# A change to a kernel

A Trainium2 kernel in raw Bass. Each change is traced through the code before it is run; then its result is given, and at the end why.

## The inputs

From the reference program:

~~~python
D_MODEL = 2048
BATCH = 1
SEQ = 512
DEPTH = 2
GRID_W = 64
HEAD_DIM = 128
A_HEADS = 8
A_KV_HEADS = 2
B_HEADS = 4
B_Q_LORA = 512
B_KV_LORA = 256
B_NOPE = 128
B_ROPE = 64
B_V = 128
C_HEADS = 4
WIN_ROWS = 8
WIN_COLS = 16
D_MIX = A_HEADS * HEAD_DIM + B_HEADS * B_V + C_HEADS * HEAD_DIM
Q_BLOCK = 128
ROPE_THETA = 10000.0
NORM_EPS = 1e-6
IN_SPLITS = (
    A_HEADS * HEAD_DIM,
    A_KV_HEADS * HEAD_DIM,
    A_KV_HEADS * HEAD_DIM,
    A_HEADS * HEAD_DIM,
    B_Q_LORA,
    B_KV_LORA,
    B_ROPE,
    B_HEADS * B_V,
    C_HEADS * HEAD_DIM,
    C_HEADS * HEAD_DIM,
    C_HEADS * HEAD_DIM,
    C_HEADS * HEAD_DIM,
)
D_IN = sum(IN_SPLITS)
D_MIX_2 = D_MODEL
EPS = 1e-6
SWA_HEAD_DIM = 64
SWA_HEADS = D_MIX_2 // 2 // SWA_HEAD_DIM
SWA_KV_HEADS = 4
SWA_GROUP = SWA_HEADS // SWA_KV_HEADS
SWA_WIDTH = SWA_HEADS * SWA_HEAD_DIM
SWA_KV_WIDTH = SWA_KV_HEADS * SWA_HEAD_DIM
WINDOW = 128
ROT_DIM = SWA_HEAD_DIM // 4
ROPE_THETA_2 = 500000.0
SG_GROUPS = 8
def setup_inputs(seed=0):
    out = dict(first_inputs(seed))
    for name, value in second_inputs(seed + 1).items():
        if name != "x":
            out[name + "_2"] = value
    return out
def setup_inputs(seed=0):
    import zlib
    import numpy as np
    out = dict(_drawn_inputs(seed))
    spreads = {}
    factors = {'b_mod_2': 4.894,
     'g_post_2': 4.7,
     'swa_sinks_2': 37.338,
     'sg_b_2': 4.845,
     'sg_ln_g_2': 8.0,
     'sg_ln_b_2': 47.18,
     'gla_b_gate_2': 6.691,
     'gla_norm_g_2': 5.774}
    for name, (base, spread) in spreads.items():
        noise = np.random.default_rng([zlib.crc32(name.encode()), seed]).standard_normal(out[name].shape)
        drawn = base * np.exp(spread * noise) if base else spread * noise
        out[name] = __import__('jax').numpy.asarray(drawn.astype(out[name].dtype))
    for name, factor in factors.items():
        out[name] = (out[name] * factor).astype(out[name].dtype)
    return out
~~~

## The kernel

This version passes the check below. Parts that the changes do not touch are left out, as marked.

~~~python
from contextlib import ExitStack
import numpy as np
import concourse.bass as bass
from concourse import mybir
F32 = mybir.dt.float32
F32R = mybir.dt.float32r
I32 = mybir.dt.int32
ALU = mybir.AluOpType
ACT = mybir.ActivationFunctionType
AX = mybir.AxisListType
P = 128
SEQ = 512
TT = SEQ // P
DM = 2048
KC = DM // P
PW = 512
ND = KC // 2
RS, RH = 2, 4
NOUT = DM // PW
NIN, NIN2 = 12, 11
NINS = NIN, NIN2
# ... lines 22 to 24 left out
A_H, A_KV, B_H, C_H = 8, 2, 4, 4
B_Q, B_KV, B_NOPE, B_ROPE, B_V = 512, 256, 128, 64, 128
GRID_W = 64
DIN1 = 5952
# ... lines 29 to 35 stand in the diff
RPB_R, RPB_C = 15, 31
RPB_P = 2 * GRID_W - 1
GM = 14
MASKED = -1e30
# ... lines 40 to 44 left out
LEVELS = 6
# ... lines 46 to 48 left out
class Count:
    def __init__(self, sem, per, credit=0):
        self.sem, self.per, self.credit = sem, per, credit
        self.made = 0
    def at(self, blk, l, n):
        return l * self.per[blk] + (self.credit + n + (2 * self.per[0] if blk else 0))
    def next(self):
        self.made += 1
        return self.sem
    def now(self, blk, l):
        return self.at(blk, l, self.made)
def tables():
    t = np.arange(SEQ)
    row, col = t // GRID_W, t % GRID_W
    def axial(width):
        n = width // 2
        inv = (np.float32(1.0) / (np.float32(10000.0) ** (np.arange(0, n, 2, dtype=np.float32) / np.float32(n)))).astype(np.float32)
        cs, sn = [], []
# ... lines 67 to 101 left out
def build(nc, io, only_first=False):
    with ExitStack() as ctx:
# ... lines 104 to 108 left out
        def sb(name, shape, dt=F32, at=None):
            size = int(np.prod(shape[1:])) * 4
            offset = place[0] if at is None else at
            t = nc.alloc_sbuf_tensor_at(name, shape, dt, offset=offset, align_bytes=4)
            if at is None:
                sb_at[name] = offset
                place[0] += size
                assert place[0] <= base + arena_bytes, (name, place[0] - base)
            return t
# ... lines 118 to 121 left out
        Y = sb("Y", [P, TT, DM])
# ... lines 123 to 129 left out
        junk = sb("junk", [P, PW])
        macc = sb("macc", [P, PW])
        mrow = sb("mrow", [1, PW])
# ... lines 133 to 138 stand in the diff
        ones = sb("ones", [P, 2])
        ss = sb("ss", [P, 64])
        rs = sb("rs", [P, 64])
# ... lines 142 to 145 left out
        ri = sb("ri", [P, 4, 2])
# ... lines 147 to 163 left out
        PP, ZQ, ZT, ZK, ZV = 0, 4096, 8192, 10240, 12288
        def view(first, *shape, of=zone):
            size = int(np.prod(shape))
            names = "abcd"[:len(shape)]
            v = of[:, first:first + size]
            if len(shape) == 1:
                return v
            return v.rearrange(f"p ({' '.join(names)}) -> p {' '.join(names)}",
                               **{n: s for n, s in zip(names, shape)})
        xs = view(0, TT, DM)
        probs = view(PP, 4, SEQ)
        probsT = view(PP + 2048, 4, SEQ)
        tanh_tmp = view(ZT, 2, PW)
        rpb_pad = view(ZV, RPB_P)
        bank = [ctx.enter_context(nc.psum_tensor(f"bank{i}", [P, 512], F32)) for i in range(8)]
        LIN, JOB, OUTB, SCORE, TURN = bank[0:4], bank[0:2], bank[2:4], bank[4:6], bank[6:8]
# ... lines 180 to 184 left out
        SIDE = bank[4:6]
        rpb_dram = nc.dram_tensor("rpb_pad", (2 * C_H * RPB_R, RPB_P), F32, kind="Internal").ap()
        g_dram = nc.dram_tensor("rpb_tiles", (2, P, C_H, GM, GRID_W), F32, kind="Internal").ap()
        mod_dram = nc.dram_tensor("mod_rows", (2, 3 * DM), F32, kind="Internal").ap()
        x_dram = io["out"].rearrange("o (t p) d -> p (o t) d", p=P)
        x_in = io["x"].rearrange("o (t p) d -> p (o t) d", p=P)
        def sem(name):
            return ctx.enter_context(nc.semaphore(name))
        def count(name, per1, per2=None, credit=0):
            return Count(sem(name), (per1, per1 if per2 is None else per2), credit)
        boot_dma = sem("boot_dma")
        boot_rpb = sem("boot_rpb")
        boot_x = [sem(f"boot_x{t}") for t in range(TT)]
        boot_pool = sem("boot_pool")
        boot_pe = sem("boot_pe")
# ... lines 200 to 207 left out
        lin_free = [count(f"lin_free{t}", NP, NP2, credit=1) for t in range(TT)]
        xp_done = count("xp_done", 2 * KC)
        xp_hi = count("xp_hi", 2 * KC)
        xp_free = count("xp_free", 2 * KC, credit=4)
        J1, J2 = 46, 29
        job_done = count("job_done", J1, J2)
        job_ev = count("job_ev", J1, J2, credit=2)
        score_done = count("score_done", UNITS, PAIRS)
        max_done = count("max_done", UNITS, 2 * PAIRS)
        exp_done = count("exp_done", UNITS, PAIRS, credit=2)
        turn_done = count("turn_done", UNITS, PAIRS, credit=4)
        pt_done = count("pt_done", UNITS, PAIRS, credit=2)
        pv_done = count("pv_done", UNITS, PAIRS, credit=4)
# ... lines 221 to 229 stand in the diff
        g_in = count("g_in", 16 * 2, 0)
        S_READY, LA_READY, SG_READY, QC_READY, Y_READY = 8, 9, 10, 11, 13
        XNEW2 = 14
# ... lines 233 to 257 left out
        x_saved = count("x_saved", 16 * TT)
# ... lines 259 to 261 left out
        mod_ev = count("mod_ev", NIN, 0, credit=1)
        mod_row = count("mod_row", 16 * NIN, 0, credit=1)
        dve_link = count("dve_link", DVE_LINKS1, DVE_LINKS2)
# ... lines 265 to 302 left out
        def turn_job(srcs, width, dst, scale=1.0):
            return ("turn", srcs, width, dst, scale)
        def mm_job(groups, n, dst, scale=1.0):
# ... lines 306 to 366 left out
        J_CG, J_GATE, J_SGT, J_SG = 11, 12, 14, 16
# ... lines 368 to 370 left out
        def _(sp):
            def double(blk, l, p, j, w, col, width=PW):
                sp.wait_ge(lo_done.sem, lo_done.at(blk, l, p * ND + j + 1 - RS))
                apart(sp)
                src = w[bass.ds(l, 1), 2 * j * P:(2 * j + 2) * P, bass.ds(col, width)]
                sp.dma_start(stage[:, j % RS, :, 0:width], src.rearrange("o (a p) n -> p (o a) n", p=P))\
                  .then_inc(w_landed[j % RS].sem, 16)
            def in_panel(l, p, col, width=PW):
                for j in range(ND):
                    double(0, l, p, j, io["w_in"], col, width)
            def out_panel(blk, l, p, w, first=0, last=ND):
                for j in range(first, last):
# ... lines 383 to 392 stand in the diff
                sp.dma_start(rows[KC:KC + 4, :], io["b_q_norm"][bass.ds(l, 1), :].rearrange("o (k p) -> (o k) p", p=P))\
                  .then_inc(small_in.sem, 16)
                sp.dma_start(rows[KC + 4:KC + 6, :], io["b_kv_norm"][bass.ds(l, 1), :].rearrange("o (k p) -> (o k) p", p=P))\
                  .then_inc(small_in.sem, 16)
                with sp.Fori(0, 2) as p:
                    in_panel(l, p, C_Q0 + p * PW)
# ... lines 399 to 412 left out
                for n, name in enumerate(("a_q_norm", "a_k_norm")):
                    src = io[name][bass.ds(l, 1), :]
                    sp.dma_start(view(PP + 2560 + n * HD, HD), src.broadcast_to([P, HD])).then_inc(a_in.sem, 16)
# ... lines 416 to 451 left out
            with sp.Fori(0, 2) as l:
# ... lines 453 to 500 left out
                sp.wait_ge(x_saved.sem, x_saved.at(1, l, 16 * TT))
                apart(sp)
                sp.dma_start(xs, x_dram).then_inc(end_in.sem, 16)
                with sp.Fori(NIN2 + 1, NP2) as p:
                    out_panel(1, l, p, io["w_out_2"])
            sp.wait_ge(x_saved.sem, x_saved.at(1, 2, 16 * TT))
            apart(sp)
        @block.tensor
        def _(pe):
            def panel(blk, l, p, width=PW, src=None, n0=0, row=None, between=None):
# ... lines 511 to 513 left out
                for j in range(ND):
                    pe.wait_ge(lo_done.sem, lo_done.at(blk, l, p * ND + j + 1))
                    for a in range(2):
                        k = 2 * j + a
                        hi_w, lo_w = whi[:, j % RH, a, 0:width], wlo[:, j % RH, a, 0:width]
                        if src is not None:
                            pe.wait_ge(xp_free.sem, xp_free.at(blk, l, n0 + k + 1))
                            if k + 4 < KC:
                                turns(blk, l, n0, k + 4, src)
                        for t in range(TT):
                            if k == 0:
                                pe.wait_ge(lin_free[t].sem, lin_free[t].at(blk, l, p))
# ... lines 526 to 532 left out
                    if j < ND - 1:
                        mm.then_inc(w_used.sem, 1)
                    if j == 0 and row is not None:
                        mod_row_sum(l, row)
                    if between:
                        between(j)
# ... lines 539 to 544 stand in the diff
                for t in range(TT):
                    tr = pe.transpose(XP[k % 4][:, tok(t)], src[:, t, tok(k)], ident[:, :])
                tr.then_inc(xp_done.sem, 1)
            def job(blk, l, n, jb):
                kind, parts, width, dst, scale = jb
                pe.wait_ge(job_ev.sem, job_ev.at(blk, l, n + 1 - 2))
                apart(pe)
                if kind == "turn":
                    for t, src in enumerate(parts):
# ... lines 554 to 595 left out
            def mod_row_sum(l, p):
                pe.wait_ge(mod_used.sem, mod_used.at(0, l, (p + 1) * KC))
                pe.wait_ge(mod_ev.sem, mod_ev.at(0, l, p))
                pe.matmul(MSUM[0:1, :], ones[:, 0:1], macc[:, :], start=True, stop=True).then_inc(mod_sum.sem, 1)
            def banks_free(l, panels, blk=0):
                for t in range(TT):
                    pe.wait_ge(lin_free[t].sem, lin_free[t].at(blk, l, panels))
            pe.sem_inc(w_used.sem, w_used.credit)
            pe.sem_inc(mod_sum.sem, mod_sum.credit)
            pe.sem_inc(lin_done.sem, lin_done.credit)
            pe.sem_inc(turn_done.sem, turn_done.credit)
# ... lines 607 to 620 stand in the diff
                banks_free(l, 4)
                pe.wait_ge(mod_ev.sem, mod_ev.at(0, l, 3))
                for n, jb in enumerate(JOBS_C):
                    job(0, l, BR_C["j0"] + n, jb)
# ... lines 625 to 627 left out
                with pe.Fori(4, 8) as p:
# ... lines 629 to 631 left out
                pe.wait_ge(mod_ev.sem, mod_ev.at(0, l, 7))
                pe.wait_ge(prep.sem, prep.at(0, l, A_READY + 1))
# ... lines 634 to 645 left out
                pe.wait_ge(mod_ev.sem, mod_ev.at(0, l, 9))
                pe.wait_ge(prep.sem, prep.at(0, l, BTM_READY + 1))
# ... lines 648 to 656 left out
                pe.wait_ge(prep.sem, prep.at(0, l, QPE_READY + 1))
# ... lines 658 to 728 left out
            def level_turns(l, g, level, t):
# ... lines 730 to 734 left out
                for w in range(2):
                    for hp in range(2):
                        src = qk_g[:, t, w, tok(hp)] if level == LEVELS else qke[:, s % 2, t % 2, w, tok(hp)]
# ... lines 738 to 842 left out
            with pe.Fori(0, 2) as l:
# ... lines 844 to 852 left out
                pe.wait_ge(prep.sem, prep.at(1, l, S_READY + 1))
# ... lines 854 to 866 left out
        def _(act):
            def split_hi(blk, l, p, j, width=PW):
                act.wait_ge(w_landed[j % RS].sem, w_landed[j % RS].at(blk, l, 16 * (p * (ND // RS) + j // RS + 1)))
# ... lines 870 to 873 left out
            def panel(blk, l, p, take, width=PW, after=True, next_width=PW, between=None, turned=None, row=None):
                if turned:
                    for k in range(2 * LEAD):
                        turned(k)
                for j in range(LEAD, ND):
                    split_hi(blk, l, p, j, width)
                    if turned:
                        turned(2 * j)
                        turned(2 * j + 1)
                    if between:
                        between(j)
                if after:
                    for j in range(LEAD):
                        split_hi(blk, l, p + 1, j, next_width)
                if row is not None:
                    mod_row_out(l, row)
                if take:
# ... lines 891 to 899 stand in the diff
                    for t in (0, 2):
                        act.wait_ge(lin_done.sem, lin_done.at(1, l, p * TT + t + 1))
                        act.activation(by_pairs(q_s[:, t, panel_of * PW:(panel_of + 1) * PW]),
                                       LIN[t][:, :].rearrange("p (g r d) -> p g r d", g=2, r=4), ACT.Copy)\
                           .then_inc(lin_free[t].sem, 1)
                return go
            def take_tanh(blk=0):
                def go(l, p):
                    for t in range(TT):
# ... lines 909 to 915 stand in the diff
                act.wait_ge(mod_sum.sem, mod_sum.at(0, l, p + 1))
                act.wait_ge(mod_row.sem, mod_row.at(0, l, 16 * p))
                act.activation(mrow[:, :], MSUM[0:1, :], ACT.Copy).then_inc(mod_ev.sem, 1)
                act.wait_ge(mod_ev.sem, mod_ev.at(0, l, p + 1))
                act.dma_start(mod_dram[bass.ds(l, 1), bass.ds(p * PW, PW)], mrow[:, :]).then_inc(mod_row.sem, 16)
            def in_panel(l, p, take, **kw):
                panel(0, l, p, take, **kw)
# ... lines 923 to 930 stand in the diff
            def turned_hi(blk, l, n0, scale):
                def go(k):
# ... lines 933 to 938 stand in the diff
                    act.wait_ge(xp_done.sem, xp_done.at(1, l, k + 1))
                    act.wait_ge(xp_free.sem, xp_free.at(1, l, k + 1 - 2))
                    act.activation(turn_tmp[:, k % 2, :], XP[k % 4][:, :], ACT.Identity, scale=cols[:, k:k + 1],
                                   bias=cols[:, KC + k:KC + k + 1]).then_inc(xp_hi.sem, 1)
# ... lines 943 to 955 left out
            def take_turn(blk, l, br, i):
# ... lines 957 to 960 left out
                act.activation(probsT[:, u % 4, 0:w], TURN[u % 2][:, 0:w], ACT.Copy).then_inc(pt_done.sem, 1)
# ... lines 962 to 968 left out
            def pair_exp(l, i):
                w = P * len(keys_of(i % 4))
                act.wait_ge(turn_done.sem, turn_done.at(1, l, i + 1 - 3))
                for e in range(2):
                    act.wait_ge(max_done.sem, max_done.at(1, l, 2 * i + e + 1))
                    ins = act.activation(probs_p[:, i % 3, e, SINK - w:SINK + 1], PAIR_SCORE[i % 2][e][:, SINK - w:SINK + 1],
                                         ACT.Exp, bias=nmx[:, i % 4, e:e + 1], scale=-1.0,
                                         accum_out=sums_s[:, i % 4, e:e + 1])
                ins.then_inc(exp_done.sem, 1)
            def pair_turned(l, i):
# ... lines 979 to 981 left out
                act.activation(probsT_p[:, i % 4, 0:w], PAIR_TURN[:, 0:w], ACT.Copy).then_inc(pt_done.sem, 1)
# ... lines 983 to 988 left out
            def out_panel(blk, l, p, after, turned=None, row=None):
                panel(blk, l, p, None, after=after, turned=turned, row=row)
                for t in range(TT):
                    act.wait_ge(sq_done.sem, sq_done.at(blk, l, TT + (p - NINS[blk]) * TT + t - 1))
                    act.wait_ge(lin_done.sem, lin_done.at(blk, l, p * TT + t + 1))
                    act.activation((mprod, junk)[t % 2][:, :], LIN[t][:, :], ACT.Square,
                                   accum_out=ss[:, bass.ds(TT + t * NOUT + p - NINS[blk], 1)]).then_inc(sq_done.sem, 1)
            act.sem_inc(exp_done.sem, exp_done.credit)
            act.sem_inc(mod_ev.sem, mod_ev.credit)
            act.sem_inc(ajob_ev.sem, ajob_ev.credit)
            act.sem_inc(mod_row.sem, mod_row.credit)
# ... lines 1000 to 1011 stand in the diff
                attention(0, l, BR_C)
                with act.Fori(4, 6) as p:
                    in_panel(l, p, take_copy(lambda t, p: zone[:, bass.ds(ZQ + t * 1024 + (p - 4) * PW, PW)]), row=p - 1)
                in_panel(l, 6, take_copy(lambda t, p: kv_a[:, t, :]), row=5)
                in_panel(l, 7, take_tanh(), row=6)
                in_panel(l, 8, take_tanh())
                attention(0, l, BR_A)
                in_panel(l, 9, take_copy(lambda t, p: cq_b[:, t, :]), next_width=B_CKV_W)
                in_panel(l, 10, take_copy(lambda t, p: ckv_b[:, t, :], B_CKV_W), width=B_CKV_W, row=7)
# ... lines 1021 to 1029 left out
                def go(j):
                    if j == 5:
                        act.wait_ge(angles_done.sem, angles_done.at(1, l, 1))
                        act.activation(rot[:, 1, :, :], rtmp[:, 2, :, :], ACT.Sin).then_inc(rot_done.sem, 1)
                        act.activation(rot[:, 0, :, :], rtmp[:, 3, :, :], ACT.Sin).then_inc(rot_done.sem, 1)
                return go
            def gelu_between(l):
                def go(j):
                    if j not in (2, 3, 4, 5):
                        return
                    x = u_g if j < 4 else v_g
                    if j == 2:
                        for t in range(TT):
                            act.wait_ge(lin_free[t].sem, lin_free[t].at(1, l, 9))
                    act.wait_ge(gelu_dve.sem, gelu_dve.at(1, l, j - 2))
                    if j % 2 == 0:
                        act.activation(gelu_tmp, x.rearrange("p t n -> p (t n)"), ACT.Square).then_inc(gelu_act.sem, 1)
                    else:
                        act.activation(gelu_tmp, gelu_tmp, ACT.Tanh, scale=GELU_B).then_inc(gelu_act.sem, 1)
                return go
            def take_decays(l, n, dst):
                act.wait_ge(ajob_done.sem, ajob_done.at(1, l, n + 1))
                act.activation(dst, OUTB[n % 2][:, 0:512], ACT.Exp).then_inc(ajob_ev.sem, 1)
            def rank_high(l):
                def go(j):
                    if j == 3:
                        act.wait_ge(cg_in.sem, cg_in.at(1, l, 16))
                        act.activation(cgw_hl[:, :, 0, :], cgw[:, :, :], ACT.Copy).then_inc(cg_hi.sem, 1)
                return go
            def soft_between(l):
                def go(j):
                    if j == ND - 1:
                        act.wait_ge(soft_dve.sem, soft_dve.at(1, l, 1))
                        act.activation(soft, soft, ACT.Exp).then_inc(soft_act.sem, 1)
                        act.wait_ge(soft_act.sem, soft_act.at(1, l, 1))
                        act.activation(soft, soft, ACT.Ln, bias=1.0).then_inc(soft_act.sem, 1)
# ... lines 1066 to 1088 left out
            with act.Fori(0, 2) as l:
# ... lines 1090 to 1110 left out
                high = turned_hi(1, l, KC, 0.5)
# ... lines 1112 to 1125 left out
        def _(dve):
            def split_lo(blk, l, p, j, width=PW):
                c = p * ND + j
                dve.wait_ge(hi_done.sem, hi_done.at(blk, l, c + 1))
                used, n = ring_free(p, j)
                dve.wait_ge(used.sem, used.at(blk, l, n))
                dve.tensor_tensor(wlo[:, j % RH, :, 0:width], stage[:, j % RS, :, 0:width],
                                  whi[:, j % RH, :, 0:width].bitcast(F32), ALU.subtract).then_inc(lo_done.sem, 1)
            def mod_pair(l, q, i):
                for k in (2 * i, 2 * i + 1):
# ... lines 1136 to 1142 left out
                    else:
                        dve.wait_ge(mod_used.sem, mod_used.at(0, l, m))
                        apart(dve)
                        dve.scalar_tensor_tensor(out=macc[:, :], in0=wmod[:, k % 2, :], scalar=csil[:, k:k + 1],
                                                 in1=macc[:, :], op0=ALU.mult, op1=ALU.add).then_inc(mod_used.sem, 1)
            def panel(blk, l, p, take, width=PW, after=True, next_width=PW, between=None, turned=None, mod=None):
# ... lines 1149 to 1151 left out
                for j in range(LEAD, ND):
# ... lines 1153 to 1158 left out
                    if mod is not None:
                        mod_pair(l, mod, j - LEAD)
                for j in range(LEAD):
                    if after:
                        split_lo(blk, l, p + 1, j, next_width)
                    if mod is not None:
                        mod_pair(l, mod, ND - LEAD + j)
                if take:
                    take(l, p)
            def take_copy(dst, width=PW, blk=0):
# ... lines 1169 to 1175 stand in the diff
                    for t in (1, 3):
                        dve.wait_ge(lin_done.sem, lin_done.at(1, l, p * TT + t + 1))
                        dve.tensor_copy(by_pairs(q_s[:, t, panel_of * PW:(panel_of + 1) * PW]),
                                        LIN[t][:, :].rearrange("p (g r d) -> p g r d", g=2, r=4)).then_inc(lin_free[t].sem, 1)
                return go
            def take_gate(ycol, n, blk=0):
                def go(l, p):
                    for t in range(TT):
                        dve.wait_ge(tanh_done.sem, tanh_done.at(blk, l, n(p) * TT + t + 1))
                        dve.scalar_tensor_tensor(out=Y[:, t, bass.ds(ycol(p), PW)], in0=tanh_tmp[:, t % 2, :], scalar=1.0,
                                                 in1=LIN[t][:, :], op0=ALU.add, op1=ALU.mult)\
                           .then_inc(lin_free[t].sem, 1)
                return go
            def rsqrt(blk, l, n, width):
                v, y, a = (nv[:, i, 0:n] for i in range(3))
                dve.wait_ge(dve_link.sem, dve_link.now(blk, l))
                dve.tensor_scalar(v, ss[:, 0:n], 1.0 / width, EPS, ALU.mult, ALU.add).then_inc(dve_link.next(), 1)
                dve.wait_ge(dve_link.sem, dve_link.now(blk, l))
                dve.tensor_scalar(a.bitcast(I32), v.bitcast(I32), 1, None, ALU.logical_shift_right).then_inc(dve_link.next(), 1)
                dve.wait_ge(dve_link.sem, dve_link.now(blk, l))
                dve.tensor_scalar(y.bitcast(I32), a.bitcast(I32), -1, 0x5F3759DF, ALU.mult, ALU.add).then_inc(dve_link.next(), 1)
                for i in range(3):
                    dve.wait_ge(dve_link.sem, dve_link.now(blk, l))
                    dve.tensor_tensor(a, y, y, ALU.mult).then_inc(dve_link.next(), 1)
                    dve.wait_ge(dve_link.sem, dve_link.now(blk, l))
                    dve.scalar_tensor_tensor(out=a, in0=a, scalar=-0.5, in1=v, op0=ALU.mult, op1=ALU.mult).then_inc(dve_link.next(), 1)
                    dve.wait_ge(dve_link.sem, dve_link.now(blk, l))
                    out = rs[:, 0:n] if i == 2 else y
                    dve.scalar_tensor_tensor(out=out, in0=a, scalar=1.5, in1=y, op0=ALU.add, op1=ALU.mult).then_inc(dve_link.next(), 1)
                dve.wait_ge(dve_link.sem, dve_link.now(blk, l))
            def normalise(blk, l):
                for t in range(TT):
                    dve.wait_ge(sq_done.sem, sq_done.at(blk, l, t + 1))
                rsqrt(blk, l, TT, DM)
                for cols_ in (slice(0, DM // 2), slice(DM // 2, DM)):
                    for t in range(TT):
                        dve.tensor_scalar(xs[:, t, cols_], Y[:, t, cols_], rs[:, t:t + 1], None, ALU.mult)\
                           .then_inc(prep.sem, 1)
            def turned_lo(blk, l, n0, scale):
                def go(k):
                    dve.wait_ge(xp_hi.sem, xp_hi.at(blk, l, n0 + k + 1))
                    s = scale if isinstance(scale, float) else scale[:, k:k + 1]
                    dve.scalar_tensor_tensor(out=act_lo[:, k, :], in0=XP[k % 4][:, :], scalar=s,
                                             in1=act_hi[:, k, :].bitcast(F32), op0=ALU.mult, op1=ALU.subtract)\
                       .then_inc(xp_free.sem, 1)
                return go
            def turned_mod(l):
                def go(k):
                    dve.wait_ge(xp_hi.sem, xp_hi.at(1, l, k + 1))
                    dve.tensor_copy(act_hi[:, k, :], turn_tmp[:, k % 2, :]).then_inc(dve_link.next(), 1)
                    dve.wait_ge(dve_link.sem, dve_link.now(1, l))
                    dve.tensor_tensor(act_lo[:, k, :], turn_tmp[:, k % 2, :], act_hi[:, k, :].bitcast(F32), ALU.subtract)\
                       .then_inc(xp_free.sem, 1)
                return go
            def take_job(blk, l, n, jb):
                kind, parts, width, dst, scale = jb
                dve.wait_ge(job_done.sem, job_done.at(blk, l, n + 1))
                if kind == "turn":
                    src = JOB[n % 2][0:width, 0:sum(s.shape[0] for s in parts)]
                else:
                    src = JOB[n % 2][:, 0:width]
                if isinstance(scale, float) and scale == 1.0:
                    dve.tensor_copy(dst, src).then_inc(job_ev.sem, 1)
                else:
                    dve.tensor_scalar(dst, src, scale, None, ALU.mult).then_inc(job_ev.sem, 1)
            def row_max(blk, l, br, i):
# ... lines 1242 to 1245 left out
                if br["name"] == "C":
                    bias = g_c[:, h, 6 - 2 * t:14 - 2 * t, :].rearrange("p m k -> p (m k)")
                    apart(dve)
                    dve.tensor_tensor_reduce(s, s, bias, 1.0, 3.0e38, ALU.add, ALU.min, nm).then_inc(max_done.sem, 1)
# ... lines 1250 to 1254 left out
                    dve.tensor_reduce(nm, s, AX.X, ALU.max, negate=True).then_inc(max_done.sem, 1)
            def finish(blk, l, br, i):
                u = br["first"] + i
# ... lines 1258 to 1264 stand in the diff
                                         op0=ALU.mult, op1=ALU.mult).then_inc(fin_done.sem, 1)
            def attention(blk, l, br, early=None):
                n = 4 * br["heads"]
# ... lines 1268 to 1274 left out
            def out_panel(blk, l, p, after, between=None, turned=None, mod=None):
                panel(blk, l, p, None, after=after, between=between, turned=turned, mod=mod)
                for t in range(TT):
# ... lines 1278 to 1287 stand in the diff
            def rope(blk, l, x, t1, t2, cos, sin, half):
                dve.tensor_tensor(t1, x, cos, ALU.mult).then_inc(dve_link.next(), 1)
                for s in range(2):
# ... lines 1291 to 1294 left out
                return dve.tensor_tensor(x, t1, t2, ALU.add)
# ... lines 1296 to 1299 left out
            def a_sums(l, t):
                nh = A_H + A_KV
                sq = view(PP, nh, HD)
                if t == 0:
                    for i in range(TT):
                        dve.wait_ge(lin_free[i].sem, lin_free[i].at(0, l, 7))
# ... lines 1306 to 1310 left out
                dve.tensor_reduce(ss[:, t * nh:(t + 1) * nh], sq, AX.X, ALU.add).then_inc(dve_link.next(), 1)
# ... lines 1312 to 1332 left out
                def go(j):
                    if j < 6:
                        a_sums(l, j - 2)
                    elif j == 6:
                        rsqrt(0, l, TT * (A_H + A_KV), HD)
                        dve.tensor_scalar(rsq[:, :, :], rs[:, 0:40].rearrange("p (t h) -> p t h", t=TT)[:, :, 0:A_H],
                                          SC_A, None, ALU.mult).then_inc(dve_link.next(), 1)
                    else:
                        a_rope(l, 0)
                return go
            def a_between2(l):
                def go(j):
                    if j < 5:
                        a_rope(l, j - 1)
                return go
            def b_between(l):
                junk = view(ZT + 1024, PW)
                def go(j):
                    if j == 2:
                        for t in range(TT):
                            dve.wait_ge(lin_free[t].sem, lin_free[t].at(0, l, 11))
                        for t in range(TT):
                            for x, o in ((cq_b[:, t, :], 0), (ckv_b[:, t, 0:B_KV], TT)):
                                dve.tensor_tensor_reduce(junk[:, 0:x.shape[-1]], x, x, float(B_Q // x.shape[-1]), 0.0,
                                                         ALU.mult, ALU.add, ss[:, o + t:o + t + 1]).then_inc(dve_link.next(), 1)
# ... lines 1358 to 1360 left out
                    elif j == 4:
                        for t in range(TT):
                            dve.tensor_scalar(cq_b[:, t, :], cq_b[:, t, :], rs[:, t:t + 1], None, ALU.mult).then_inc(dve_link.next(), 1)
                            dve.tensor_scalar(ckv_b[:, t, 0:B_KV], ckv_b[:, t, 0:B_KV], rs[:, TT + t:TT + t + 1], None,
                                              ALU.mult).then_inc(dve_link.next(), 1)
                    elif j == 5:
                        dve.wait_ge(b_in.sem, b_in.at(0, l, 48))
                        dve.wait_ge(dve_link.sem, dve_link.now(0, l))
                        rope(0, l, ckv_b[:, :, B_KV:B_CKV_W], view(PP + 3584, TT, B_ROPE), view(PP + 3840, TT, B_ROPE),
                             cos_b, sin_b, 16).then_inc(prep.sem, 1)
                return go
            dve.sem_inc(lo_done.sem, lo_done.credit)
            for c in lin_free:
                dve.sem_inc(c.sem, c.credit)
            for c in (xp_free, job_ev, fin_done, prep):
                dve.sem_inc(c.sem, c.credit)
            dve.wait_ge(boot_act, 1)
            dve.scalar_tensor_tensor(out=csil[:, :], in0=ctmp[:, :], scalar=1.0, in1=JOB[0][:, 0:KC],
# ... lines 1379 to 1391 stand in the diff
                        dve.wait_ge(g_in.sem, g_in.at(0, l, 32))
# ... lines 1393 to 1399 stand in the diff
                panel(0, l, 3, take_gate(lambda p: Y_C, lambda p: 0), mod=3)
                for n, jb in enumerate(JOBS_C):
                    take_job(0, l, BR_C["j0"] + n, jb)
                dve.wait_ge(dve_link.sem, dve_link.now(0, l))
                attention(0, l, BR_C)
                with dve.Fori(4, 6) as p:
                    panel(0, l, p, take_copy(lambda t, p: zone[:, bass.ds(ZQ + t * 1024 + (p - 4) * PW, PW)]), mod=p)
                panel(0, l, 6, take_copy(lambda t, p: kv_a[:, t, :]), mod=6)
                panel(0, l, 7, take_gate(lambda p: 0, lambda p: 1), between=a_between1(l))
# ... lines 1409 to 1424 left out
                for t in range(TT):
# ... lines 1426 to 1429 left out
                    if t == TT - 1:
                        done.then_inc(prep.sem, 1)
# ... lines 1432 to 1438 left out
                def gain_landed(j):
                    if j == ND - 1:
                        dve.wait_ge(gain_in.sem, gain_in.at(0, l, 16))
                out_panel(0, l, NIN, True, gain_landed, turned=turned_lo(0, l, KC, 0.5))
                with dve.Fori(NIN + 1, NP - 1) as p:
                    out_panel(0, l, p, True, mod=p - 4)
# ... lines 1445 to 1450 stand in the diff
                turn3 = 2 * np.pi - turn1 - turn2
                def go(j):
                    if j != 3:
# ... lines 1454 to 1475 left out
                    dve.tensor_scalar(cosine, prod, -1.0, np.pi / 2, ALU.mult, ALU.add).then_inc(angles_done.sem, 1)
                return go
            def pair_job(l, n):
                _, _, dst = turned_pair(n)
                dve.wait_ge(job_done.sem, job_done.at(1, l, n + 1))
                if n < J_QT:
                    dve.tensor_copy(dst, PAIR_JOB[:, :]).then_inc(job_ev.sem, 1)
                else:
                    dve.tensor_scalar(dst, PAIR_JOB[:, :], -S_SC, None, ALU.mult).then_inc(job_ev.sem, 1)
# ... lines 1485 to 1612 left out
            def spatial(l, n):
                dve.wait_ge(job_done.sem, job_done.at(1, l, J_SG + n + 1))
                for i in range(2):
                    g = 2 * n + i
                    tmp = view(PP + (n % 2) * PW + i * 256, TT, SG_C)
                    src = SIDE[(J_SG + n) % 2][:, i * 256:(i + 1) * 256].rearrange("p (t c) -> p t c", t=TT)
# ... lines 1619 to 1631 left out
                def go(j):
                    if j == 5:
                        dve.wait_ge(cg_hi.sem, cg_hi.at(1, l, 1))
                        dve.tensor_tensor(cgw_hl[:, :, 1, :], cgw[:, :, :], cgw_hl[:, :, 0, :].bitcast(F32), ALU.subtract)\
                           .then_inc(cg_lo.sem, 1)
                return go
            def gates_between(l):
                def go(j):
                    if j == 2:
                        dve.wait_ge(job_done.sem, job_done.at(1, l, J_CG + 1))
                        dve.tensor_copy(cgT[0:2 * G_RANK, :], SIDE[J_CG % 2][0:2 * G_RANK, :]).then_inc(job_ev.sem, 1)
                    if j == 6:
                        for pr in range(2):
                            dve.wait_ge(job_done.sem, job_done.at(1, l, J_GATE + pr + 1))
                            dve.tensor_tensor(lg[:, pr * 512:(pr + 1) * 512].rearrange("p (t n) -> p t n", t=2),
                                              SIDE[(J_GATE + pr) % 2][:, :].rearrange("p (t n) -> p t n", t=2),
                                              over(gate_b, 2), ALU.add).then_inc(job_ev.sem, 1)
                        dve.wait_ge(job_ev.sem, job_ev.at(1, l, J_GATE + 2))
                        dve.scalar_tensor_tensor(out=soft, in0=lg, scalar=-1.0, in1=lg, op0=ALU.mult, op1=ALU.min)\
                           .then_inc(soft_dve.sem, 1)
                return go
            def gla(l):
# ... lines 1654 to 1695 left out
                for g in range(4 * (LEVELS + 1)):
# ... lines 1697 to 1703 left out
                    for e in range(2):
                        dst = sacc[:, t, e, :].rearrange("p (h n) -> p h n", h=2)
# ... lines 1706 to 1783 left out
        def _(pool):
# ... lines 1785 to 1793 left out
            def mod_loads(l, p):
                for k in range(KC):
                    pool.wait_ge(mod_used.sem, mod_used.at(0, l, p * KC + k + 1 - 2))
                    apart(pool)
                    src = io["w_mod_2"][bass.ds(l, 1), k * P:(k + 1) * P, bass.ds(p * PW, PW)]
                    pool.dma_start(wmod[:, k % 2, :], src.rearrange("o p n -> (o p) n"))\
                        .then_inc(mod_landed[k % 2].sem, 16)
            def bias_tiles(l):
                for h in range(C_H):
                    for rr in range(2):
                        src = bass.AP(tensor=rpb_dram.tensor,
# ... lines 1805 to 1820 left out
def kernel(**inputs):
# ... lines 1822 to 1829 left out
    io = {name: nc.dram_tensor(f"in_{name}", a.shape, mybir.dt.from_np(a.dtype), kind="ExternalInput").ap()
          for name, a in arrays.items()}
    io["out"] = nc.dram_tensor("out_0", (1, SEQ, DM), F32, kind="ExternalOutput").ap()
# ... lines 1833 to 1835 left out
~~~

## The check

Each version is built for the chip and then run in the instruction-level simulator with its race detector on. The run must end, and the outputs must be finite and agree with the reference within bounds. A version can fail by a data race, a semaphore race, a deadlock, NaN or inf, wrong values, a read of memory that it has not written, or a refusal by the build. The simulator fills memory that was never written with NaN and refuses most reads of bytes that still belong to an earlier tile.

## Change 1, to the kernel above

~~~diff
--- before.py
+++ after.py
@@ -29,7 +29,7 @@
 A_Q0, B_CQ0, B_CKV0, B_G0, C_Q0 = 0, 2560, 3072, 3392, 3904
 B_CKV_W = B_KV + B_ROPE
 LEAD = 2
-DVE_LINKS1, DVE_LINKS2 = 236, 293
+DVE_LINKS1, DVE_LINKS2 = 301, 293
 SC_A, SC_B, SC_C = HD ** -0.5, (B_NOPE + B_ROPE) ** -0.5, HD ** -0.5
 Y_B, Y_C = 1024, 1536
 UNITS = 64
@@ -133,6 +133,8 @@
         ident = sb("ident", [P, P])
         gmask = sb("gmask", [P, GRID_W])
         rows = sb("rows", [P, P])
+        rows_c = sb("rows_c", [P, P])
+        xr = sb("xr", [P, 2, TT])
         cols = sb("cols", [P, 96])
         csil = sb("csil", [P, KC])
         ctmp = sb("ctmp", [P, KC])
@@ -221,9 +223,9 @@
         fin_done = count("fin_done", UNITS, PAIRS, credit=2)
         sq_done = count("sq_done", TT + TT * NOUT, TT + TT * NOUT)
         tanh_done = count("tanh_done", 16, 16)
-        prep = count("prep", 15, 18, credit=TT)
-        XS_READY, A_READY, BTM_READY, QPE_READY = 0, 8, 9, 10
-        XNEW = 11
+        prep = count("prep", 12, 18, credit=2 * TT)
+        XR_READY, A_READY, BTM_READY, QPE_READY = 0, 1, 2, 3
+        XS_READY = 0
         small_in = count("small_in", 16 * 3, 16 * 6)
         a_in = count("a_in", 16 * 3, 0)
         b_in = count("b_in", 16 * 3, 0)
@@ -383,10 +385,7 @@
                     double(blk, l, p, j, w, (p - NINS[blk]) * PW)
             def spread(dst, src, landed):
                 sp.dma_start(dst, src.broadcast_to([P, src.shape[-1]])).then_inc(landed.sem, 16)
-            sp.dma_start(rows[0:KC, :], io["c_2"].rearrange("o (k p) -> (o k) p", p=P)).then_inc(boot_dma, 16)
-            for t in range(TT):
-                sp.dma_start(Y[:, t, :], x_in[:, t, :]).then_inc(boot_x[t], 16)
-            sp.wait_ge(boot_pe, 1)
+            sp.dma_start(rows_c[0:KC, :], io["c_2"].rearrange("o (k p) -> (o k) p", p=P)).then_inc(boot_dma, 16)
             with sp.Fori(0, 2) as l:
                 sp.dma_start(rows[0:KC, :], io["norm_pre"][bass.ds(l, 1), :].rearrange("o (k p) -> (o k) p", p=P))\
                   .then_inc(small_in.sem, 16)
@@ -539,6 +538,8 @@
             def turns(blk, l, n0, k, src):
                 if src is Y and blk == 1 and k == Y_C // P:
                     pe.wait_ge(prep.sem, prep.at(1, l, Y_READY + 1))
+                if blk == 0 and n0 == 0 and k % (KC // 2) == 0:
+                    pe.wait_ge(prep.sem, prep.at(0, l, (2 * k // KC - 1) * TT))
                 if src is xs and k % (KC // 2) == 0:
                     pe.wait_ge(prep.sem, prep.at(blk, l, XS_READY + (2 * k // KC + 1) * TT))
                 pe.wait_ge(xp_free.sem, xp_free.at(blk, l, n0 + k + 1 - 4))
@@ -607,14 +608,17 @@
             pe.sem_inc(pv_done.sem, pv_done.credit)
             pe.wait_ge(boot_pool, 7)
             pe.wait_ge(boot_dma, 16)
-            pe.transpose(JOB[0][:, 0:KC], rows[0:KC, :], ident[0:KC, 0:KC]).then_inc(boot_pe, 1)
+            pe.transpose(JOB[0][:, 0:KC], rows_c[0:KC, :], ident[0:KC, 0:KC]).then_inc(boot_pe, 1)
             pe.wait_ge(boot_dve, 1)
             with pe.Fori(0, 2) as l:
                 pe.wait_ge(small_in.sem, small_in.at(0, l, 48))
                 pe.wait_ge(lin_free[0].sem, lin_free[0].at(0, l, 0))
                 job(0, l, 0, turn_job([rows[0:KC + 6, :]], P, None))
                 pe.wait_ge(job_ev.sem, job_ev.at(0, l, 1))
-                panel(0, l, 0, src=xs)
+                for t in range(TT):
+                    pe.wait_ge(boot_x[t], 16)
+                pe.wait_ge(mod_ev.sem, mod_ev.at(0, l, 0))
+                panel(0, l, 0, src=Y)
                 apart(pe)
                 with pe.Fori(1, 4) as p:
                     panel(0, l, p, row=p - 1)
@@ -891,9 +895,12 @@
                     take(l, p)
             def take_copy(dst, width=PW, blk=0):
                 def go(l, p):
+                    if blk == 0:
+                        act.wait_ge(prep.sem, prep.at(0, l, XR_READY + 1))
                     for t in (0, 2):
                         act.wait_ge(lin_done.sem, lin_done.at(blk, l, p * TT + t + 1))
-                        act.activation(dst(t, p), LIN[t][:, 0:width], ACT.Copy).then_inc(lin_free[t].sem, 1)
+                        act.activation(dst(t, p), LIN[t][:, 0:width], ACT.Copy,
+                                       scale=1.0 if blk else xr[:, 0, t:t + 1]).then_inc(lin_free[t].sem, 1)
                 return go
             def take_queries(panel_of):
                 def go(l, p):
@@ -909,7 +916,8 @@
                         act.wait_ge(lin_done.sem, lin_done.at(blk, l, p * TT + t + 1))
                         if t >= 2:
                             act.wait_ge(lin_free[t - 2].sem, lin_free[t - 2].at(blk, l, p + 1))
-                        act.activation(tanh_tmp[:, t % 2, :], LIN[t][:, :], ACT.Tanh, scale=0.5)\
+                        act.activation(tanh_tmp[:, t % 2, :], LIN[t][:, :], ACT.Tanh,
+                                       scale=0.5 if blk else xr[:, 1, t:t + 1])\
                            .then_inc(tanh_done.sem, 1)
                 return go
             def mod_row_out(l, p):
@@ -923,8 +931,6 @@
             def square_sums(blk, l):
                 for t in range(TT):
                     act.wait_ge(prep.sem, prep.at(blk, l, t + 1 - TT))
-                    if blk == 0:
-                        act.wait_ge(boot_x[t], 16)
                     act.dma_start(x_dram[:, t, :], Y[:, t, :]).then_inc(x_saved.sem, 16)
                     act.activation(xs[:, t, :], Y[:, t, :], ACT.Square, accum_out=ss[:, t:t + 1])\
                        .then_inc(sq_done.sem, 1)
@@ -933,6 +939,24 @@
                     act.wait_ge(xp_done.sem, xp_done.at(blk, l, n0 + k + 1))
                     s = scale if isinstance(scale, float) else scale[:, k:k + 1]
                     act.activation(act_hi[:, k, :], XP[k % 4][:, :], ACT.Copy, scale=s).then_inc(xp_hi.sem, 1)
+                return go
+            def turned_then_saved(l):
+                high = turned_hi(0, l, 0, cols)
+                def go(k):
+                    high(k)
+                    if k == 2 * LEAD - 1:
+                        for t in range(TT):
+                            act.wait_ge(boot_x[t], 16)
+                            act.wait_ge(prep.sem, prep.at(0, l, t + 1 - TT))
+                            act.dma_start(x_dram[:, t, :], Y[:, t, :]).then_inc(x_saved.sem, 16)
+                return go
+            def squares_between(l):
+                def go(j):
+                    t = j - 3
+                    if 0 <= t < TT:
+                        act.wait_ge(sq_done.sem, sq_done.at(0, l, t))
+                        act.activation(view(ZT, DM), Y[:, t, :], ACT.Square, accum_out=ss[:, t:t + 1])\
+                           .then_inc(sq_done.sem, 1)
                 return go
             def turned_mod(l):
                 def go(k):
@@ -1000,12 +1024,14 @@
             act.sem_inc(pt_done.sem, pt_done.credit)
             act.wait_ge(boot_pe, 1)
             act.activation(ctmp[:, :], JOB[0][:, 0:KC], ACT.Tanh, scale=0.5).then_inc(boot_act, 1)
+            for t in range(TT):
+                act.dma_start(Y[:, t, :], x_in[:, t, :]).then_inc(boot_x[t], 16)
             with act.Fori(0, 2) as l:
-                square_sums(0, l)
                 for j in range(LEAD):
                     split_hi(0, l, 0, j)
                 act.wait_ge(job_ev.sem, job_ev.at(0, l, 1))
-                in_panel(l, 0, take_copy(lambda t, p: view(0, TT, PW)[:, t, :]), turned=turned_hi(0, l, 0, cols))
+                in_panel(l, 0, take_copy(lambda t, p: view(0, TT, PW)[:, t, :]), turned=turned_then_saved(l),
+                         between=squares_between(l))
                 in_panel(l, 1, take_copy(lambda t, p: view(2048, TT, PW)[:, t, :]), row=0)
                 in_panel(l, 2, take_copy(lambda t, p: v_c[:, t, :]), row=1)
                 in_panel(l, 3, take_tanh(), row=2)
@@ -1169,7 +1195,11 @@
                 def go(l, p):
                     for t in (1, 3):
                         dve.wait_ge(lin_done.sem, lin_done.at(blk, l, p * TT + t + 1))
-                        dve.tensor_copy(dst(t, p), LIN[t][:, 0:width]).then_inc(lin_free[t].sem, 1)
+                        if blk:
+                            dve.tensor_copy(dst(t, p), LIN[t][:, 0:width]).then_inc(lin_free[t].sem, 1)
+                        else:
+                            dve.tensor_scalar(dst(t, p), LIN[t][:, 0:width], xr[:, 0, t:t + 1], None, ALU.mult)\
+                               .then_inc(lin_free[t].sem, 1)
                 return go
             def take_queries(panel_of):
                 def go(l, p):
@@ -1258,7 +1288,9 @@
                 h, t = i // 4, i % 4
                 dve.wait_ge(pv_done.sem, pv_done.at(blk, l, u + 1))
                 total, dv = sm[:, u % 4:u % 4 + 1], HD
-                dve.reciprocal(ri[:, u % 4, 0:1], total).then_inc(dve_link.next(), 1)
+                dve.reciprocal(ri[:, u % 4, 1:2], total).then_inc(dve_link.next(), 1)
+                dve.wait_ge(dve_link.sem, dve_link.now(blk, l))
+                dve.tensor_tensor(ri[:, u % 4, 0:1], ri[:, u % 4, 1:2], xr[:, 0, t:t + 1], ALU.mult).then_inc(dve_link.next(), 1)
                 dve.wait_ge(dve_link.sem, dve_link.now(blk, l))
                 y = Y[:, t, br["y"] + h * dv:br["y"] + (h + 1) * dv]
                 dve.scalar_tensor_tensor(out=y, in0=OUTB[u % 2][:, 0:dv], scalar=ri[:, u % 4, 0:1], in1=y,
@@ -1278,10 +1310,37 @@
                     dve.wait_ge(sq_done.sem, sq_done.at(blk, l, TT + (p - NINS[blk]) * TT + t + 1))
                     dve.tensor_tensor(Y[:, t, bass.ds((p - NINS[blk]) * PW, PW)], LIN[t][:, :],
                                       zone[:, bass.ds(ZT + (p - NINS[blk]) * PW, PW)], ALU.mult).then_inc(lin_free[t].sem, 1)
+            def residual_half(c):
+                cs = slice(c * DM // 2, (c + 1) * DM // 2)
+                for t in range(TT):
+                    dve.scalar_tensor_tensor(out=Y[:, t, cs], in0=Y[:, t, cs], scalar=rs[:, t:t + 1], in1=xs[:, t, cs],
+                                             op0=ALU.mult, op1=ALU.add).then_inc(prep.sem, 1)
+            def root_between(l):
+                def go(j):
+                    if j == ND - 1:
+                        for t in range(TT):
+                            dve.wait_ge(sq_done.sem, sq_done.at(0, l, t + 1))
+                        rsqrt(0, l, TT, DM)
+                        dve.tensor_scalar(xr[:, 1, :], rs[:, 0:TT], 0.5, None, ALU.mult).then_inc(dve_link.next(), 1)
+                        dve.tensor_copy(xr[:, 0, :], rs[:, 0:TT]).then_inc(prep.sem, 1)
+                        dve.wait_ge(prep.sem, prep.at(0, l, XR_READY + 1))
+                return go
+            def turned_with_rest(l):
+                low = turned_lo(0, l, 0, cols)
+                def go(k):
+                    low(k)
+                    if k == 1:
+                        split_lo(0, l, 0, 1)
+                    if k == 2 * LEAD - 1 and l > 0:
+                        residual_half(1)
+                return go
             def residual(blk, l):
                 dve.tensor_reduce(ss[:, 0:TT], ss[:, TT:TT + TT * NOUT].rearrange("p (t q) -> p t q", t=TT), AX.X, ALU.add).then_inc(dve_link.next(), 1)
                 rsqrt(blk, l, TT, DM)
                 dve.wait_ge(end_in.sem, end_in.at(blk, l, 16))
+                if blk == 0:
+                    residual_half(0)
+                    return
                 for t in range(TT):
                     dve.scalar_tensor_tensor(out=Y[:, t, :], in0=Y[:, t, :], scalar=rs[:, t:t + 1], in1=xs[:, t, :],
                                              op0=ALU.mult, op1=ALU.add).then_inc(prep.sem, 1)
@@ -1379,13 +1438,11 @@
                                      op0=ALU.add, op1=ALU.mult).then_inc(boot_dve, 1)
             dve.wait_ge(boot_dve, 1)
             dve.tensor_scalar(csil[:, :], csil[:, :], 0.5, None, ALU.mult).then_inc(boot_dve, 1)
-            with dve.Fori(0, 2) as l:
+            for l in range(2):
                 dve_link.made = 0
                 dve.wait_ge(job_done.sem, job_done.at(0, l, 1))
                 dve.tensor_copy(cols[:, 0:KC + 6], JOB[0][:, 0:KC + 6]).then_inc(job_ev.sem, 1)
-                normalise(0, l)
-                for j in range(LEAD):
-                    split_lo(0, l, 0, j)
+                split_lo(0, l, 0, 0)
                 dve.wait_ge(job_ev.sem, job_ev.at(0, l, 1))
                 def mask_bias(j):
                     if j == 4:
@@ -1393,7 +1450,7 @@
                         g = view(ZQ, C_H * GM, GRID_W)
                         dve.scalar_tensor_tensor(out=g, in0=g, scalar=-1.0, in1=over(gmask[:, :], C_H * GM),
                                                  op0=ALU.mult, op1=ALU.subtract).then_inc(dve_link.next(), 1)
-                panel(0, l, 0, take_copy(lambda t, p: view(0, TT, PW)[:, t, :]), turned=turned_lo(0, l, 0, cols), mod=0)
+                panel(0, l, 0, take_copy(lambda t, p: view(0, TT, PW)[:, t, :]), turned=turned_with_rest(l), between=root_between(l), mod=0)
                 panel(0, l, 1, take_copy(lambda t, p: view(2048, TT, PW)[:, t, :]), mod=1)
                 panel(0, l, 2, take_copy(lambda t, p: v_c[:, t, :]), between=mask_bias, mod=2)
                 dve.wait_ge(x_saved.sem, x_saved.at(0, l, 16 * TT))
@@ -1445,6 +1502,7 @@
                 out_panel(0, l, NP - 1, False, mod=NIN - 1)
                 residual(0, l)
                 assert dve_link.made == DVE_LINKS1, dve_link.made
+            residual_half(1)
             def angles(l):
                 prod, turns, sine, cosine, part1, part2 = (rtmp[:, i, :, :] for i in range(6))
                 turn1, turn2 = 6.28125, 0.0019350051879882812
~~~

### Trace

1. Hunks in order.
- `DVE_LINKS1` 236 to 301.
- New SBUF `rows_c` [P,P] and `xr` [P,2,TT], 512 + 32 bytes per partition.
- `prep` becomes 12 per block-0 trip with credit 8; indices renamed, `XNEW` dropped.
- SP: c_2 goes to `rows_c`; x loads and the `boot_pe` wait go.
- PE: new `prep` waits in `turns`; boot transpose reads `rows_c`; panel 0 transposes `Y` after `boot_x` and `mod_ev`.
- ACT: `take_copy` and `take_tanh` scale by `xr`; x save moves to k = 3, squares to j = 3..6 into `view(ZT, DM)`; ACT issues the x loads.
- DVE: `take_copy` scales; `finish` multiplies by `xr`; residual is split in halves; `root_between`, `turned_with_rest`; Python loop over l; trailing `residual_half(1)`.

2. Does `prep` still add up? Block 0 makes XR, A, BTM, QPE (indices 0..3), four for half 0, four for half 1: 12. The DVE's opening `sem_inc` uses the credit, 8. Trip 0 reaches 12 after QPE, 16 after half 0; half 1 brings 17..20 in trip 1 at k = 3, before XR makes 21. `prep.at(0,1,1)` = 12+8+1 = 21. Trip 1 ends at 28, and the trailing half makes 29..32. Block 1 base is 24+8 = 32; `prep.at(1,0,t+1-4)` is 29..32. Each matches its tile.

3. PE gates: k = 0 waits `at(0,l,-4)`: 4 in trip 0, 16 in trip 1, which is half 0. k = 8 waits `at(0,l,0)`: 8, then 20, which is half 1. Transposes k = 0..7 read columns 0..1023, while half 1 writes 1024..2047. They are disjoint, and k = 8 reads only after 20.

4. Can trip 1 deadlock at k = 3? DVE does `split_lo(0,l,0,0)`, then `low(0)`, `low(1)`, `split_lo` j = 1, `low(2)`, `low(3)`, `residual_half(1)`. Lines 1149 to 1151 are left out; ACT's printed twin runs `turned(k)` for k = 0..3 first. PE at weight pair 0 needs lo_done 1, made before; it waits `xp_free` 1 and issues turn 4. Pair 1 needs lo_done 2, made after `low(1)`. ACT runs `high(3)` before its `prep` waits, and `low(3)` needs only `xp_hi` 4. PE's turn 8, issued at k = 4, waits for half 1, which needs nothing later from PE. ACT's saves wait 17..20, which half 1 makes. No cycle here.

5. The squares: ACT at j = 3..6 makes sq_done 1..4; DVE waits for them at j = 7. `turned(2*j)` and `turned(2*j+1)` on ACT precede `between`, and DVE's low 12 and 13 at j = 6 need only those. ACT waits XR after its splits for panel 1. SP's panel-1 pair 1 needs lo_done 8, made by DVE's j = 7 split; its place ahead of `between` is in left-out lines 1153 to 1158. Were `between` first, DVE would still need only sq_done 4 from ACT's j = 6, so nothing blocks.

6. Is `Y` loaded before each reader? PE waits all `boot_x[t]`; ACT waits them at k = 3, before square j = 3. DVE first writes `Y` in panel 3, after `x_saved` at 64(l+1) and after it waited sq_done. Each `boot_x[t]` has one DMA, and the four saves are waited only at their full sum, so the Trainium skill's shared-semaphore warning about partial counts is avoided.

7. Could x_dram be overwritten while the earlier `xs` load reads it? DVE waits `end_in` before half 0, and ACT's trip-1 save waits on half 1's `prep`. Ordered.

8. Zone use: `xs` is 0..8191 and must survive until half 1 of trip 1. Squares write 8192..10239, disjoint. The gain at ZT was last read by DVE's out panel, before half 1; ACT waited 17..20 before squaring. Panel 0's copies to 0..2047 follow XR. The g load into ZQ (4096..7679) has its wait in left-out lines. Any wait that covers all of panel 0's transposes also covers half 1, since turn 8 follows it. After the last trip `square_sums(1,0)` overwrites `xs[:, t, :]` only after tile t's half 1.

9. `rs` in half 1: residual's `rsqrt` ends with a `dve_link` wait, and `rs` stays until `root_between`, long after k = 3. `ss[:, t]` is rewritten by ACT only after half 1's `prep`, after rsqrt read it. The squares share one output view; each waits `sq_done.at(0,l,t)`, closing the write-after-write.

10. Does `finish` read fresh scalars? Reciprocal writes `ri[...,1:2]`, a link wait follows, the product writes `ri[...,0:1]`, another wait follows, then it is the scalar. The Trainium skill says a Vector scalar written by the Vector op just before, and read with no semaphore between the two, is stale; both are guarded. `xr[:,0]` is followed by a `prep` wait on DVE. `xr[:,1]` is written just before `xr[:,0]` on the same in-order engine, and ACT passed XR in panel 0 before its first tanh.

11. Link count: 64 finishes add one each, root adds one; the moved `rsqrt` is neutral: 236+65 = 301. UNITS = 64 is (8+4+4) heads by 4. `made` resets in both Python trips and the assert runs in each.

12. Values: q, k, v and latents are multiplied by the token's root in both `take_copy` halves. Gates are LIN·(tanh(0.5·rs·LIN)+1), lacking one rs; `finish` supplies it with `xr[:, 0, t]`, t = i % 4 indexing the query tile, the same t as `y`. For B, dv = HD = 128 = B_V, so it is covered. EPS and width are the same. The output transposes with n0 = KC skip the new gate.

13. PSUM: normalise's removal takes away an indirect order for the XP banks. The new `mod_ev.at(0,l,0)`, 1 then 13, orders ACT's last MSUM read before trip 1's transposes. LIN[0] is gated by `lin_free`. Boot job 0 reuses JOB[0] after `boot_dve`. Which banks XP and MSUM occupy is left out.

14. Boot rows: `small_in` can write `rows` at once, since the c_2 transpose now reads `rows_c[0:KC]`, filled under `boot_dma` 16. The removed `boot_pe` wait protected only the shared buffer.

15. Operands: `scale=xr[:, 0, t:t+1]` with ACT.Copy has the [P,1] form `turned_hi` uses; DVE `tensor_scalar` reads one PSUM tensor and an SBUF scalar. Both are legal by the Trainium skill. Python l in `at` gives int plus expression, as credit plus n already does. `XNEW` has no printed use left, and the 544 bytes cannot be summed against the left-out arena.

16. Weighing: no printed line yields a fault. The riskiest access is the delayed `residual_half(1)`, writing `Y` beside PE transposes and ACT saves. It is closed by `pe.wait_ge(prep.sem, prep.at(0, l, (2 * k // KC - 1) * TT))` and by ACT's `prep.at(0, l, t + 1 - TT)`. Remaining risk is in unseen zone loads, bank aliases and space. The forecast is a pass.

Verdict before the run: it passes the check (chance of passing: 81 in 100).

### Result

The version passed the check. It also gave the right result on a Trainium2 chip.

## Why change 1 passed

A near version failed with a data race:

~~~text
PsumBankConflict: PSUM bank conflict (core 0): PE WRITE(bank7) and the earlier Activation READ(bank7) both use PSUM bank 7, partitions 0-31, and nothing orders them: the earlier instruction is Activation instruction #372 and engine PE is only synchronized with Activation instructions through #371.
Prior Instruction I-11078 : ACT Activation wait:S[mod_row]>=R[Activation_tmp_11075] out=[dt.float32@mrow_61_set:[[512, 1], [1, 512]]] in=[dt.float32@bank7_set:[[512, 1], [1, 512]], 0, 1, 0] func=ActivationFunctionType.Copy  update:S[mod_ev]++1
[cut]
~~~

From that version to this one:

~~~diff
--- before.py
+++ after.py
@@ -618,4 +618,5 @@
                 for t in range(TT):
                     pe.wait_ge(boot_x[t], 16)
+                pe.wait_ge(mod_ev.sem, mod_ev.at(0, l, 0))
                 panel(0, l, 0, src=Y)
                 apart(pe)
~~~

The place that could most easily have broken is PSUM bank 7 at the start of a block-0 trip. ACT's `act.activation(mrow[:, :], MSUM[0:1, :], ACT.Copy).then_inc(mod_ev.sem, 1)` reads MSUM. The message puts that read in bank 7, and PE's write without an order is likely one of the next trip's first transposes into `XP[k % 4]`.

Before the change, ACT ran `square_sums(0, l)` after that copy. `normalise` waited for `sq_done`, and PE waited for `prep` before transposing `xs`, so PE was ordered behind the copy. The change removes that chain: PE transposes `Y`, and its wait at k = 0 asks only for `prep` 4 or 16.

The line `pe.wait_ge(mod_ev.sem, mod_ev.at(0, l, 0))` supplies the order. With credit 1 and twelve rows a trip it waits for 1, then 13, so trip 1 starts after all twelve row copies. The near version differs only by lacking it. Its message has PE synchronized through ACT #371 while the MSUM copy is #372, with the update `mod_ev`. The trip is not named; trip 1 is likely.

The deciding rule, from the message and the Trainium skill's PSUM page, is that two engines may not touch one bank and quadrant with nothing ordering them.

The trace in hindsight. The forecast was right. Step 13 decided it: it names the lost order, the new wait and its values 1 and 13. It left the banks open; the message puts MSUM in bank 7.

Step 6 is false in "DVE first writes `Y` in panel 3": that holds for trip 0. In trip 1 the first write is `residual_half(1)` at k = 3 of panel 0, ordered by `prep` 17 to 20, as steps 3 and 4 count.

Steps 4, 5, 8 and 15 rested partly on left-out lines (panel order, the g load's wait, arena space). Step 10 took the order of the `xr[:, 1]` write from the queue alone. The pass settles these for the checker; the chip run shows a right result.

To carry over. When a change removes a stage whose semaphore chain ran through several engines, list every PSUM bank read that the chain ordered indirectly, and check that the first write of the next loop trip still waits for the last such read, with the count computed for that trip.
